# A change to a kernel

A Trainium2 kernel in Tile for eight cores. Each change is traced through the code before it is run; then its result is given, and at the end why.

## The reference

~~~python
import math
import jax, jax.numpy as jnp
from jax import lax
import numpy as np
D_MODEL = 2048
BATCH = 1
SEQ = 256
DEPTH = 2
N_EVEN = (DEPTH + 1) // 2
N_ODD = DEPTH // 2
D_HY = D_MODEL // 2
D_SC = D_MODEL // 2
HY_STREAMS = 3
SC_STREAMS = 3
D_IN = HY_STREAMS * D_HY + SC_STREAMS * D_SC
SHORT_W = 3
FILTER_BANDS = 16
EMB_DIM = 1 + 2 * FILTER_BANDS
FILTER_HIDDEN = 64
DECAY_TARGET = 1e-2
FAST_DECAY_PCT = 0.3
SLOW_DECAY_PCT = 1.5
POOL_WINDOWS = (2, 4, 8, 16)
N_POOL_GROUPS = len(POOL_WINDOWS)
D_POOL_G = D_MODEL // N_POOL_GROUPS
D_FF = 4 * D_MODEL
NORM_EPS = 1e-6
kernel_name = "hybrid_hyena_shortconv_pool_encoder"
def rmsnorm(u, g):
    u32 = u.astype(jnp.float32)
    r = lax.rsqrt(jnp.mean(u32 * u32, axis=-1, keepdims=True) + NORM_EPS)
    return (u32 * r * g.astype(jnp.float32)).astype(u.dtype)
def dwconv3(u, w, b=None):
    up = jnp.pad(u, ((0, 0), (1, 1), (0, 0)))
    y = up[:, :-2] * w[0] + up[:, 1:-1] * w[1] + up[:, 2:] * w[2]
    return y if b is None else y + b
def hyena_filters(L, w1, b1, w2, b2, w3, b3, freq):
    f32 = jnp.float32
    t = jnp.linspace(0.0, 1.0, L, dtype=f32)[:, None]
    w_pos = 2.0 * math.pi * jnp.arange(L, dtype=f32)[:, None] / L
    bands = jnp.linspace(1e-4, FILTER_BANDS - 1, FILTER_BANDS, dtype=f32)[None, :]
    ang = w_pos * bands
    emb = jnp.concatenate([t, jnp.cos(ang), -jnp.sin(ang)], axis=-1)
    fr = freq.astype(f32)
    h = jnp.sin(fr * (emb @ w1.astype(f32) + b1.astype(f32)))
    h = jnp.sin(fr * (h @ w2.astype(f32) + b2.astype(f32)))
    h = h @ w3.astype(f32) + b3.astype(f32)
    max_decay = math.log(DECAY_TARGET) / FAST_DECAY_PCT
    min_decay = math.log(DECAY_TARGET) / SLOW_DECAY_PCT
    deltas = jnp.linspace(min_decay, max_decay, D_HY, dtype=f32)[None, :]
    window = jnp.exp(-t * jnp.abs(deltas))
    return h[:, :D_HY] * window, h[:, D_HY:] * window
def two_sided_fftconv(v, h_fwd, h_bwd, bias):
    L = v.shape[1]
    v32 = v.astype(jnp.float32)
    k = jnp.concatenate([h_fwd, jnp.zeros((1, D_HY), jnp.float32), h_bwd[:0:-1]], axis=0)
    V = jnp.fft.rfft(v32, n=2 * L, axis=1)
    K = jnp.fft.rfft(k, n=2 * L, axis=0)
    y = jnp.fft.irfft(V * K[None], n=2 * L, axis=1)[:, :L]
    return (y + v32 * bias.astype(jnp.float32)).astype(v.dtype)
def hyena_shortconv_mixer(h, w_in, hy_short_w, hy_short_b, f_w1, f_b1, f_w2, f_b2, f_w3, f_b3,
                          freq, hy_bias, sc_conv_w, w_out):
    L = h.shape[1]
    z = h @ w_in
    hy = dwconv3(z[..., :HY_STREAMS * D_HY], hy_short_w, hy_short_b)
    x0, x1, v = jnp.split(hy, HY_STREAMS, axis=-1)
    h_fwd, h_bwd = hyena_filters(L, f_w1, f_b1, f_w2, f_b2, f_w3, f_b3, freq)
    y_a = x0 * two_sided_fftconv(v * x1, h_fwd, h_bwd, hy_bias)
    gb, gc, xv = jnp.split(z[..., HY_STREAMS * D_HY:], SC_STREAMS, axis=-1)
    y_b = gb * dwconv3(gc * xv, sc_conv_w)
    return jnp.concatenate([y_a, y_b], axis=-1) @ w_out
def centred_mean(u, r):
    L = u.shape[1]
    cs = jnp.pad(lax.cumsum(u.astype(jnp.float32), axis=1), ((0, 0), (1, 0), (0, 0)))
    t = jnp.arange(L)
    lo = jnp.maximum(t - r, 0)
    hi = jnp.minimum(t + r + 1, L)
    s = cs[:, hi] - cs[:, lo]
    cnt = (hi - lo).astype(jnp.float32)[None, :, None]
    return (s / cnt).astype(u.dtype)
def pool_mixer(h, pool_w, pool_scale):
    outs = []
    for g, w in enumerate(POOL_WINDOWS):
        u = h[..., g * D_POOL_G:(g + 1) * D_POOL_G]
        d = centred_mean(u, w // 2) - u
        outs.append(d @ pool_w[g])
    return jnp.concatenate(outs, axis=-1) * pool_scale
def setup_float32(seed: int = 0) -> dict:
    key = jax.random.key(0)
    ks = jax.random.split(key, 20)
    nrm = lambda k, shape, s: jax.random.normal(k, shape, jnp.float32) * s
    return {
        "x": nrm(ks[0], (BATCH, SEQ, D_MODEL), 1.0),
        "norm_g": 1.0 + nrm(ks[1], (DEPTH, 4, D_MODEL), 0.05),
        "mix_w_in": nrm(ks[2], (N_EVEN, D_MODEL, D_IN), D_MODEL ** -0.5),
        "hy_short_w": nrm(ks[3], (N_EVEN, SHORT_W, HY_STREAMS * D_HY), SHORT_W ** -0.5),
        "hy_short_b": nrm(ks[4], (N_EVEN, HY_STREAMS * D_HY), 0.02),
        "hy_filt_w1": nrm(ks[5], (N_EVEN, EMB_DIM, FILTER_HIDDEN), EMB_DIM ** -0.5),
        "hy_filt_b1": nrm(ks[6], (N_EVEN, FILTER_HIDDEN), 0.02),
        "hy_filt_w2": nrm(ks[7], (N_EVEN, FILTER_HIDDEN, FILTER_HIDDEN), FILTER_HIDDEN ** -0.5),
        "hy_filt_b2": nrm(ks[8], (N_EVEN, FILTER_HIDDEN), 0.02),
        "hy_filt_w3": nrm(ks[9], (N_EVEN, FILTER_HIDDEN, 2 * D_HY), FILTER_HIDDEN ** -0.5),
        "hy_filt_b3": nrm(ks[10], (N_EVEN, 2 * D_HY), 0.02),
        "hy_freq": 1.0 + nrm(ks[11], (N_EVEN, FILTER_HIDDEN), 0.05),
        "hy_bias": nrm(ks[12], (N_EVEN, D_HY), 0.5),
        "sc_conv_w": nrm(ks[13], (N_EVEN, SHORT_W, D_SC), SHORT_W ** -0.5),
        "mix_w_out": nrm(ks[14], (N_EVEN, D_HY + D_SC, D_MODEL), (D_HY + D_SC) ** -0.5),
        "pool_w": nrm(ks[15], (N_ODD, N_POOL_GROUPS, D_POOL_G, D_POOL_G), D_POOL_G ** -0.5),
        "pool_scale": 1.0 + nrm(ks[16], (N_ODD, D_MODEL), 0.1),
        "mlp_w1": nrm(ks[17], (DEPTH, D_MODEL, D_FF), D_MODEL ** -0.5),
        "mlp_w2": nrm(ks[18], (DEPTH, D_FF, D_MODEL), D_FF ** -0.5),
    }
def reference_float32(x, norm_g, mix_w_in, hy_short_w, hy_short_b, hy_filt_w1, hy_filt_b1, hy_filt_w2,
              hy_filt_b2, hy_filt_w3, hy_filt_b3, hy_freq, hy_bias, sc_conv_w, mix_w_out,
              pool_w, pool_scale, mlp_w1, mlp_w2):
    for i in range(DEPTH):
        g = norm_g[i]
        j = i // 2
        h = rmsnorm(x, g[0])
        if i % 2 == 0:
            m = hyena_shortconv_mixer(h, mix_w_in[j], hy_short_w[j], hy_short_b[j],
                                      hy_filt_w1[j], hy_filt_b1[j], hy_filt_w2[j], hy_filt_b2[j],
                                      hy_filt_w3[j], hy_filt_b3[j], hy_freq[j], hy_bias[j],
                                      sc_conv_w[j], mix_w_out[j])
        else:
            m = pool_mixer(h, pool_w[j], pool_scale[j])
        x = x + rmsnorm(m, g[1])
        h = rmsnorm(x, g[2])
        f = jnp.square(jax.nn.relu(h @ mlp_w1[i])) @ mlp_w2[i]
        x = x + rmsnorm(f, g[3])
    return x
_drawn_inputs = setup_float32
def setup_float32(seed=0):
    import zlib
    import numpy as np
    out = dict(_drawn_inputs(seed))
    spreads = {}
    factors = {}
    for name, (base, spread) in spreads.items():
        noise = np.random.default_rng([zlib.crc32(name.encode()), seed]).standard_normal(out[name].shape)
        drawn = base * np.exp(spread * noise) if base else spread * noise
        out[name] = __import__('jax').numpy.asarray(drawn.astype(out[name].dtype))
    for name, factor in factors.items():
        out[name] = (out[name] * factor).astype(out[name].dtype)
    return out
def setup_inputs():
    return {k: jnp.asarray(v).astype(jnp.bfloat16) for k, v in setup_float32(0).items()}
def reference(**inputs):
    out = reference_float32(**{k: v.astype(jnp.float32) for k, v in inputs.items()})
    return jax.tree.map(lambda v: v.astype(jnp.bfloat16), out)
~~~

## The kernel

This version passes the check below. Parts that the changes do not touch are left out, as marked.

~~~python
import contextlib
import math
import numpy as np
import ml_dtypes
import concourse.bass as bass
from concourse import mybir
BF = mybir.dt.bfloat16
F32 = mybir.dt.float32
ALU = mybir.AluOpType
ACTF = mybir.ActivationFunctionType
AX = mybir.AxisListType
P = 128
D = 2048
# ... lines 14 to 25 stand in the diff
FT = FF // P
EPS = 1e-6
GROUPS = [list(range(NC))]
N3 = "R p f -> S p R f"
# ... lines 30 to 37 left out
def _tables():
# ... lines 39 to 43 left out
    fwd = np.concatenate([cos, sin], axis=1)
    t = np.linspace(0.0, 1.0, L).astype(np.float32).astype(np.float64)
    bands = np.linspace(1e-4, 15.0, 16)
    a = (2.0 * math.pi * np.arange(L) / L)[:, None] * bands[None, :]
    emb = np.concatenate([t[:, None], np.cos(a), -np.sin(a)], axis=1)
    lo = math.log(1e-2) / 1.5
    hi = math.log(1e-2) / 0.3
# ... lines 51 to 75 stand in the diff
    estack = stack.enter_context(contextlib.ExitStack())
    ep = estack.enter_context(tc.sbuf_pool(name="early", bufs=1))
    stack.enter_context(tc.manual_schedule(engines={mybir.EngineType.PE, mybir.EngineType.SP, mybir.EngineType.DVE, mybir.EngineType.Activation}))
    x = ins["x"]
    V, A, G, T = nc.vector, nc.scalar, nc.gpsimd, nc.tensor
    def mm_ps():
        return pp.tile([P, 512], F32, name="mm", tag="mm", bufs=5)
    def tr_ps():
        return pp.tile([P, 1024], BF, name="tr", tag="mm", bufs=5)
    def sm_ps():
        return pp.tile([P, 512], F32, name="sm", tag="sm", bufs=3)
    x_tok = ep.tile([P, 2, D], BF, name="x_tok")
    nc.sync.dma_start(out=x_tok[:, 0, :], in_=x[0, 0:P, :])
# ... lines 89 to 95 stand in the diff
    V.memset(rows[:], 0.0)
    for w in range(3):
        A.dma_start(
            out=rows[3 * w : 3 * w + 3, :],
            in_=ins["hy_short_w"][0, w, :].rearrange("(s c) -> s c", s=3)[:, bass.ds(pid_act * CH, CH)],
# ... lines 101 to 105 left out
    g_rows = ep.tile([P, P], BF, name="g_rows")
    G.dma_start(out=g_rows[:], in_=ins["norm_g"][:, :, :].flatten().rearrange("(r c) -> r c", c=P))
    G.dma_start(out=rows[16:17, 0:64], in_=ins["hy_filt_b1"][:, :])
    G.dma_start(out=rows[17:18, 0:64], in_=ins["hy_filt_b2"][:, :])
    G.dma_start(out=rows[18:19, 0:64], in_=ins["hy_freq"][:, :])
    emb_s = ep.tile([33, L], F32, name="emb_s")
    G.dma_start(out=emb_s[:], in_=emb_d[:, :])
    w1f_b = ep.tile([33, 64], BF, name="w1f_b")
    G.dma_start(out=w1f_b[:], in_=ins["hy_filt_w1"][0, :, :])
    G.dma_start(out=rows[12:15, :], in_=ins["sc_conv_w"][0, :, :])
    G.dma_start(out=rows[32:48, :], in_=ins["pool_scale"][0, :].rearrange("(r c) -> r c", c=P))
    w2f_b = ep.tile([64, 64], BF, name="w2f_b")
    G.dma_start(out=w2f_b[:], in_=ins["hy_filt_w2"][0, :, :])
    bias_row = ep.tile([1, P], BF, name="bias_row")
    G.dma_start(out=bias_row[:], in_=ins["hy_bias"][:, :])
    w1f = ep.tile([33, 64], F32, name="w1f")
    G.tensor_copy(w1f[:], w1f_b[:])
    w2f = ep.tile([64, 64], F32, name="w2f")
    G.tensor_copy(w2f[:], w2f_b[:])
    w3f = ep.tile([65, 2, CH], BF, name="w3f")
# ... lines 126 to 132 stand in the diff
    w_in_src = ins["mix_w_in"][0, :, :].rearrange("(k p) (s c) -> p s k c", p=P, s=6)
    def load_win(s, k0=0, k1=DT):
        nc.sync.dma_start(out=w_in[:, s, k0:k1, :], in_=w_in_src[:, s, k0:k1, bass.ds(pid_sp * CH, CH)])
    load_win(1, 0, 8)
# ... lines 137 to 150 left out
    load_win(0)
    nc.sync.dma_start(out=fwd_s[:], in_=fwd_d[:, :].rearrange("(a p) f -> p a f", p=P))
    load_win(4)
    load_win(5)
# ... lines 155 to 164 stand in the diff
    for q in range(2):
        nc.sync.dma_start(
            out=w_out[:, :, q * DH : (q + 1) * DH],
            in_=ins["mix_w_out"][0, :, q * DH : (q + 1) * DH].rearrange("(h r) c -> r h c", h=2)[
                bass.ds(pid_sp * CH, CH), :, :
            ],
        )
    W1 = [wp.tile([P, DT, FF], BF, name="w1_0", tag="w1"), None]
    W2 = [wp.tile([P, FT, D], BF, name="w2_0"), None]
    poolw = wp.tile([P, 16, 512], BF, name="poolw")
    wq, issued = [], []
    def load_w1(i):
        src = ins["mlp_w1"][i, :, :].rearrange("(k p) c -> p k c", p=P)
# ... lines 178 to 185 left out
    def load_w2(i):
        src = ins["mlp_w2"][i, :, :].rearrange("(k p) c -> p k c", p=P)
# ... lines 188 to 202 left out
    def issue(n, after=None):
        for i in range(n):
            dst, src = wq.pop(0)
            ld = nc.sync.dma_start(out=dst, in_=src)
            if len(issued) > 1:
                behind(ld, issued[-2], "two weight chunks in flight")
            if i == 0 and after is not None:
                behind(ld, after, "weight chunk after an exchange")
            issued.append(ld)
# ... lines 212 to 218 left out
    ones_bf = cp.tile([P, P], BF, name="ones_bf")
# ... lines 220 to 230 left out
    def bcd(v, t):
        return v.unsqueeze(2).to_broadcast([P, DT, t])
    def bct(v, t):
        return v.unsqueeze(1).to_broadcast([P, DT, t])
    g_ps = tr_ps()
    T.transpose(g_ps[:, 0:P], g_rows[:], ident[:])
    gT = cp.tile([P, 8, DT], F32, name="gT")
    V.tensor_copy(gT[:].rearrange("p a b -> p (a b)"), g_ps[:, 0:P])
    ss0 = ep.tile([P, 2], F32, name="ss0")
    scr = ep.tile([P, D], BF, name="scr")
    for t in range(2):
        A.activation(scr[:], x_tok[:, t, :], ACTF.Square, accum_out=ss0[:, t : t + 1])
# ... lines 243 to 248 stand in the diff
            for k in range(4):
                dt = 4 * q + k
                T.transpose(
                    tp[:, k * L + t * P : k * L + (t + 1) * P], x_tok[:, t, dt * P : (dt + 1) * P], ident[:]
# ... lines 253 to 265 left out
    rT = cp.tile([P, P], F32, name="rT")
# ... lines 267 to 281 left out
    g12 = cp.tile([P, 2, DT], F32, name="g12")
# ... lines 283 to 320 left out
    def filt4():
        kps = sm_ps()
        for fi in range(4):
            src = hs if fi < 2 else hd
# ... lines 325 to 429 left out
    tt = TA + TB
    for dt in range(DT):
        T.transpose(xp[:, dt * tt : (dt + 1) * tt], x_own[:, dt * P : (dt + 1) * P], ident[0:tt, 0:tt])
    xv = xp[:, 0 : DT * tt].rearrange("p (d t) -> p d t", d=DT)
    A.copy(x0[0][:], xv[:, :, 0:TA])
# ... lines 435 to 440 stand in the diff
    seq = [(pr, 0, 0), (pr, 1, 1), (pr, 2, 2), (pr, 3, 3), (pi, 0, 2), (pi, 1, 3), (pi, 2, 0), (pi, 3, 1)]
    for j, (src, a, b) in enumerate(seq):
        T.matmul(yps[:, 0:L], src[:, a, :], inv_s[:, b, :], start=(j == 0), stop=(j == 7))
    V.tensor_tensor(yT[:, 0, :], yps[:, 0:L], c0[:], ALU.mult)
    estack.close()
    ap = stack.enter_context(tc.sbuf_pool(name="late", bufs=1, reuse_waits="tile"))
    def a2a(dst, src, stream):
        with tc.collective(replica_groups=GROUPS, shared_outs=[dst], sems=1, stream=stream) as cc:
            (recv,) = cc.sems
            inc = cc.remote_dma_broadcast_einops(dst, src, remote_sem=recv, rearrange="R p S f -> S p R f")
            cc.wait_inc(recv, inc, acquire=[dst])
    def gather(dst, src, stream):
        with tc.collective(replica_groups=GROUPS, shared_outs=[dst], sems=1, stream=stream) as cc:
            (recv,) = cc.sems
            inc = cc.remote_dma_broadcast_einops(dst, src, remote_sem=recv, repeat=N3)
            cc.wait_inc(recv, inc, acquire=[dst])
    def reduce_scatter(dst, src, stream):
        with tc.collective(
            replica_groups=GROUPS, shared_outs=[dst], shared_ins=[src], sems=1, stream=stream
        ) as cc:
            (recv,) = cc.sems
            inc = cc.remote_dma_broadcast_einops(
                dst, src, remote_sem=recv, reduce="R p S f -> S p f", op=ALU.add
            )
            cc.wait_inc(recv, inc, acquire=[dst], acquire_for_writing=[src])
    def fold(recv, width):
        ps = mm_ps()
# ... lines 468 to 478 stand in the diff
        V.reciprocal(dst, dst)
    def slab(name, t, dtype=F32, bufs=1):
        return ap.tile([P, DT, t], dtype, name=name, tag=name, bufs=bufs)
# ... lines 482 to 506 stand in the diff
            if ft % 2 == 0:
                cell["ps"] = mm_ps()
            ps = cell["ps"]
            h = ft % 2
            for k in range(DT):
                mm = T.matmul(
                    ps[:, h * n : (h + 1) * n],
                    w[:, k, ft * P : (ft + 1) * P],
                    X[:, :, k, :],
                    start=(k == 0),
                    stop=(k == DT - 1),
                )
                if k == 0:
                    last["mm"] = mm
            if h == 1:
                rl = ap.tile([P, 2 * n], F32, name="rl", tag="rl", bufs=2)
                A.activation(rl[:], ps[:, 0 : 2 * n], ACTF.Relu)
                A.activation(act[:, ft - 1 : ft + 1, :].rearrange("p a t -> p (a t)"), rl[:], ACTF.Square)
        return [lambda ft=ft: step(ft) for ft in range(FT)]
    def run(steps, hooks=None):
        hooks = dict(hooks or {})
        for i, st in enumerate(steps):
            for fn in hooks.pop(i, ()):
                fn()
            st()
        for i in sorted(hooks):
# ... lines 533 to 540 stand in the diff
    e4 = [None, None]
    st1 = [dict(), dict()]
    def c1_send(h):
        _, t, n = OWN[h]
        d = st1[h]
        d["rv"] = ap.tile([P, NC, DT * t], BF, name=f"rv{h}", tag=f"rv{h}")
        a2a(d["rv"][:], Fb[h][:].rearrange("p s d t -> p s (d t)"), h)
        X1[h] = ap.tile([P, NC, DT, t], BF, name=f"X1_{h}", tag=f"X{h}")
    def c1_norm(h):
        _, t, n = OWN[h]
        d = st1[h]
        mps = fold(d["rv"], DT * t)
        ms = mps[:, 0 : DT * t].rearrange("p (d t) -> p d t", d=DT)
        sq = slab(f"sq{h}", t, BF)
# ... lines 555 to 557 left out
        ssp = sumsq(sq, t)
# ... lines 559 to 561 left out
        xs = slab(f"xs{h}", t, BF)
        d["xs"] = V.tensor_tensor(xs[:], mgg[:], x0g[h][:], ALU.add)
        gather(X1[h][:].rearrange("p r d t -> p r (d t)"), xs[:].rearrange("p d t -> p (d t)"), h)
        mg = slab(f"mg{h}", t)
        V.tensor_tensor(mg[:], ms, bcd(gT[:, 1, :], t), ALU.mult)
# ... lines 567 to 667 stand in the diff
            for c in range(4):
# ... lines 669 to 838 stand in the diff
~~~

## The check

Each version is built for the chip and then run in the instruction-level simulator with its race detector on. The run must end, and the outputs must be finite and agree with the reference within bounds. A version can fail by a data race, a semaphore race, a deadlock, NaN or inf, wrong values, a read of memory that it has not written, or a refusal by the build. The simulator fills memory that was never written with NaN and refuses most reads of bytes that still belong to an earlier tile. Tile gives a tile its slot at its first write; tiles of one tag take their slots in the order in which the code first writes them, while other ready work may be reordered; a deadlock over slots is found when the kernel is built.

## Change 1, to the kernel above

~~~diff
--- before.py
+++ after.py
@@ -14,12 +14,13 @@
 DT = D // P
 L = 256
 NC = 8
-HALO = 8
-TA, TB = 17, 15
+TA, TB = 16, 16
 NA, NB = TA * NC, TB * NC
 OWN = ((0, TA, NA), (NA, TB, NB))
-TQ = 16
-WIN = TQ + 2 * HALO
+T1 = (15, 17)
+S1 = (0, 15 * NC)
+TM = max(T1)
+JL, IL = 6, 3
 DH = 1024
 CH = DH // NC
 FF = 8192 // NC
@@ -51,25 +52,42 @@
     deltas = np.linspace(lo, hi, DH)
     win = np.exp(-t[:, None] * np.abs(deltas)[None, :])
     win = win.reshape(L, NC, CH).transpose(1, 0, 2)
-    cnt = np.zeros((2, NC, 4, TQ))
-    for g, w in enumerate((2, 4, 8, 16)):
-        r = w // 2
-        tt = np.arange(L)
-        c = np.minimum(tt + r + 1, L) - np.maximum(tt - r, 0)
-        cnt[:, :, g, :] = (1.0 / c).reshape(2, NC, TQ)
-    return fwd, emb, win, cnt.transpose(1, 0, 2, 3)
+    band = np.zeros((NC, 8, 16, 2, 3, 3, TM))
+    for c in range(NC):
+        for h in range(2):
+            for o in range(3):
+                for t in range(16):
+                    src = 16 * (c + o - 1 + 7 * h) + 16 * h + t
+                    if not 0 <= src < L:
+                        continue
+                    for q in range(T1[h]):
+                        dst = S1[h] + T1[h] * c + q
+                        for j in range(8):
+                            for i in range(2):
+                                r = 2 ** ((8 * i + j) // 4)
+                                m = 1.0 / (min(dst + r + 1, L) - max(dst - r, 0)) if abs(src - dst) <= r else 0.0
+                                band[c, j, t, h, o, i, q] = m - (1.0 if src == dst else 0.0)
+                            band[c, j, t, h, o, 2, q] = 1.0 if src == dst else 0.0
+    band = band.reshape(NC, P, 18 * TM)
+    jmask = np.repeat(np.eye(8), 16, axis=0)
+    blk = np.tile(np.eye(16), (8, 8))
+    blk17 = np.zeros((P, P))
+    blk17[: JL * T1[1], : JL * T1[1]] = np.tile(np.eye(T1[1]), (JL, JL))
+    return fwd, emb, win, band, jmask, np.concatenate([blk, blk17], axis=1)
 def kernel(tc, ins, outs):
     nc = tc.nc
     bf = ml_dtypes.bfloat16
-    fwd, emb, win, cnt = _tables()
+    fwd, emb, win, band, jmask, blk = _tables()
     fwd_d = nc.inline_tensor(fwd.astype(bf), name="c_fwd")
     emb_d = nc.inline_tensor(np.ascontiguousarray(emb.T).astype(np.float32), name="c_emb")
     win_d = nc.inline_tensor(np.ascontiguousarray(win).astype(bf), name="c_win")
-    cnt_d = nc.inline_tensor(np.ascontiguousarray(cnt).reshape(NC, 8 * TQ).astype(np.float32), name="c_cnt")
+    band_d = nc.inline_tensor(np.ascontiguousarray(band).astype(bf), name="c_band")
+    jm_d = nc.inline_tensor(jmask.astype(bf), name="c_jm")
+    blk_d = nc.inline_tensor(blk.astype(np.float32), name="c_blk")
     ident_d = nc.inline_tensor(np.eye(P).astype(bf), name="c_ident")
     with contextlib.ExitStack() as stack:
-        _emit(tc, nc, ins, outs[0], stack, fwd_d, emb_d, win_d, cnt_d, ident_d)
-def _emit(tc, nc, ins, out, stack, fwd_d, emb_d, win_d, cnt_d, ident_d):
+        _emit(tc, nc, ins, outs[0], stack, fwd_d, emb_d, win_d, band_d, jm_d, blk_d, ident_d)
+def _emit(tc, nc, ins, out, stack, fwd_d, emb_d, win_d, band_d, jm_d, blk_d, ident_d):
     wp = stack.enter_context(tc.sbuf_pool(name="wts", bufs=1))
     cp = stack.enter_context(tc.sbuf_pool(name="cst", bufs=1))
     pp = stack.enter_context(tc.psum_pool(name="ps", bufs=1))
@@ -89,7 +107,7 @@
     nc.sync.dma_start(out=x_tok[:, 1, :], in_=x[0, P:L, :])
     pid_sp = nc.sync.partition_id()
     pid_act = A.partition_id()
-    pid_dve = V.partition_id()
+    pid_pe = T.partition_id()
     ident = cp.tile([P, P], BF, name="ident")
     G.dma_start(out=ident[:], in_=ident_d[:, :])
     rows = ep.tile([P, P], BF, name="rows")
@@ -126,7 +144,9 @@
     win_s = ep.tile([P, 2, CH], BF, name="win_s")
     fwd_s = ep.tile([P, 2, 512], BF, name="fwd_s")
     inv_s = ep.tile([P, 4, L], BF, name="inv_s")
-    cnt_s = cp.tile([P, 2, 4, TQ], F32, name="cnt_s")
+    band_s = ep.tile([P, 18, TM], BF, name="band_s")
+    jm_s = ep.tile([P, 8], BF, name="jm_s")
+    blk_s = cp.tile([P, 2, P], F32, name="blk_s")
     x_own = ep.tile([TA + TB, D], BF, name="x_own")
     wA = wp.tile([P, 8 * D], BF, name="wA", tag="wA")
     w_in = wA[:, 0 : 6 * D].rearrange("p (s k c) -> p s k c", s=6, k=DT)
@@ -155,10 +175,9 @@
     for t0, tn, n in OWN:
         r0_ = 0 if t0 == 0 else TA
         nc.sync.dma_start(out=x_own[r0_ : r0_ + tn, :], in_=x[0, bass.ds(pid_sp * tn + t0, tn), :])
-    nc.sync.dma_start(
-        out=cnt_s[:].rearrange("p a b c -> p (a b c)"),
-        in_=cnt_d[bass.ds(pid_sp, 1), :].to_broadcast([P, 8 * TQ]),
-    )
+    nc.sync.dma_start(out=band_s[:].rearrange("p a t -> p (a t)"), in_=band_d[bass.ds(pid_sp, 1), :, :].rearrange("o p f -> p (o f)"))
+    nc.sync.dma_start(out=jm_s[:], in_=jm_d[:, :])
+    nc.sync.dma_start(out=blk_s[:].rearrange("p a c -> p (a c)"), in_=blk_d[:, :])
     load_win(3, 0, 8)
     load_win(3, 8, DT)
     w_out = wA[:, 6 * D :].rearrange("p (h c) -> p h c", h=2)
@@ -243,6 +262,45 @@
     r0 = ep.tile([P, 2], F32, name="r0")
     A.activation(r0[:], ss0[:], ACTF.Sqrt, bias=eps_t[:], scale=1.0 / D)
     xgT = ep.tile([P, DT, L], BF, name="xgT")
+    ident_f = cp.tile([P, P], F32, name="ident_f")
+    gR3 = cp.tile([P, 2 * P], F32, name="gR3")
+    gR7 = cp.tile([JL * T1[1], IL * P], F32, name="gR7")
+    band = [cp.tile([P, 3, 3, 8, T1[h]], BF, name=f"band{h}") for h in range(2)]
+    def row_gains():
+        A.copy(ident_f[:], ident[:])
+        ps = sm_ps()
+        for i in range(2):
+            q = 3 * DT + 8 * i
+            sel = ep.tile([P, 8, 16], BF, name="sel", tag="sel", bufs=2)
+            G.tensor_copy(sel[:], ident[:, q : q + 8].unsqueeze(2).to_broadcast([P, 8, 16]))
+            T.matmul(
+                ps[:, i * P : (i + 1) * P], sel[:].rearrange("p j t -> p (j t)"), g_rows[:], start=True, stop=True
+            )
+        A.copy(gR3[:], ps[:, 0 : 2 * P])
+        ps = sm_ps()
+        t = T1[1]
+        for i in range(IL):
+            nj = (DT - i + IL - 1) // IL
+            q = 7 * DT + i
+            sel = ep.tile([P, JL, t], BF, name="sel7", tag="sel7", bufs=IL)
+            G.memset(sel[:], 0.0)
+            G.tensor_copy(
+                sel[:, 0:nj, :], ident[:, q : q + IL * (nj - 1) + 1 : IL].unsqueeze(2).to_broadcast([P, nj, t])
+            )
+            T.matmul(
+                ps[0 : JL * t, i * P : (i + 1) * P], sel[:].rearrange("p j t -> p (j t)"), g_rows[:], start=True, stop=True
+            )
+        A.copy(gR7[:], ps[0 : JL * t, 0 : IL * P])
+    def spread_bands():
+        for h in range(2):
+            for o in range(3):
+                k = 9 * h + 3 * o
+                G.tensor_tensor(
+                    band[h][:, o, :, :, :],
+                    band_s[:, k : k + 3, 0 : T1[h]].unsqueeze(2).to_broadcast([P, 3, 8, T1[h]]),
+                    jm_s[:].unsqueeze(1).unsqueeze(3).to_broadcast([P, 3, 8, T1[h]]),
+                    ALU.mult,
+                )
     for q in range(DT // 4):
         tp = tr_ps()
         for t in range(2):
@@ -435,6 +493,8 @@
     A.copy(x0[1][:], xv[:, :, TA:tt])
     for h, (_, tn, _) in enumerate(OWN):
         G.tensor_tensor(x0g[h][:], x0[h][:], bcd(gT[:, 2, :], tn), ALU.mult)
+    row_gains()
+    spread_bands()
     zgb = zstream(3)
     V.tensor_tensor(yT[:, 1, :], zgb[:, 0:L], cbr[:], ALU.mult)
     yps = sm_ps()
@@ -468,11 +528,22 @@
         for r in range(NC):
             T.matmul(ps[:, 0:width], ident[:], recv[:, r, :], start=(r == 0), stop=(r == NC - 1))
         return ps
-    def sumsq(sq, t, tmajor=False):
+    def fold_rows(recv, t):
+        ps = mm_ps()
+        for i in range(2):
+            for r in range(NC):
+                T.matmul(
+                    ps[0 : 8 * t, i * P : (i + 1) * P],
+                    recv[:, r, i * 8 * t : (i + 1) * 8 * t],
+                    ident[:],
+                    start=(r == 0),
+                    stop=(r == NC - 1),
+                )
+        return ps
+    def sumsq(sq, t):
         ps = sm_ps()
         for dt in range(DT):
-            v = sq[:, :, dt] if tmajor else sq[:, dt, :]
-            T.matmul(ps[:, 0:t], ones_bf[:], v, start=(dt == 0), stop=(dt == DT - 1))
+            T.matmul(ps[:, 0:t], ones_bf[:], sq[:, dt, :], start=(dt == 0), stop=(dt == DT - 1))
         return ps
     def rstd(dst, src):
         A.activation(dst, src, ACTF.Sqrt, bias=eps_t[:], scale=1.0 / D)
@@ -482,25 +553,29 @@
     def small(name, t):
         return ap.tile([P, t], F32, name=name, tag=name, bufs=2)
     last = {}
-    def project_steps(w, act, nk, n, t, F, v_evac=False):
+    def project_steps(w, act, nk, n, t, F, v_evac=False, order=None):
         def step(ct):
+            tiles = (ct, ct + 1) if order is None else order[ct : ct + 2]
             ps = mm_ps()
-            for h in range(2):
+            for h, dt in enumerate(tiles):
+                if dt is None:
+                    continue
                 for k in range(nk):
                     T.matmul(
                         ps[:, h * n : (h + 1) * n],
-                        w[:, k, (ct + h) * P : (ct + h + 1) * P],
+                        w[:, k, dt * P : (dt + 1) * P],
                         act(k),
                         start=(k == 0),
                         stop=(k == nk - 1),
                     )
-            src = ps[:, 0 : 2 * n].rearrange("p (a s t) -> p a s t", a=2, s=NC)
-            dst = F[:, :, ct : ct + 2, :].rearrange("p s a t -> p a s t")
+            m = 2 - tiles.count(None)
+            src = ps[:, 0 : m * n].rearrange("p (a s t) -> p a s t", a=m, s=NC)
+            dst = F[:, :, ct : ct + m, :].rearrange("p s a t -> p a s t")
             if v_evac and (ct // 2) % 2 == 0:
                 last["ins"] = V.tensor_copy(dst, src)
             else:
                 last["ins"] = A.copy(dst, src)
-        return [lambda ct=ct: step(ct) for ct in range(0, DT, 2)]
+        return [lambda ct=ct: step(ct) for ct in range(0, len(order or range(DT)), 2)]
     def up_steps(w, X, n, act):
         cell = {}
         def step(ft):
@@ -533,8 +608,8 @@
             for fn in hooks[i]:
                 fn()
     Fb = [None, None]
-    def new_F(h, t):
-        Fb[h] = ap.tile([P, NC, DT, t], BF, name=f"F{h}", tag=f"F{h}")
+    def new_F(h, t, slots=DT):
+        Fb[h] = ap.tile([P, NC, slots, t], BF, name=f"F{h}", tag=f"F{h}")
         return Fb[h]
     X1 = [None, None]
     x1 = [None, None]
@@ -567,101 +642,110 @@
         V.tensor_tensor(mg[:], mg[:], bct(r[:], t), ALU.mult)
         x1[h] = slab(f"x1_{h}", t)
         V.tensor_tensor(x1[h][:], mg[:], x0[h][:], ALU.add)
-    def own_sq(xt, h, t):
-        e4[h] = slab(f"sq{h}", t, BF)
-        A.activation(e4[h][:], xt, ACTF.Square)
-    def own_stats(h, t):
-        ssp = sumsq(e4[h], t)
-        m = small(f"rr{h}", t)
-        V.tensor_scalar(m[:], ssp[:, 0:t], 1.0 / D, EPS, ALU.mult, ALU.add)
-        e4[h] = small(f"e4{h}", t)
-        V.scalar_tensor_tensor(e4[h][:], m[:], EPS, m[:], ALU.mult, ALU.mult)
-    X2 = [
-        cp.tile([P, HALO + NA, DT], BF, name="X2a"),
-        cp.tile([P, 2 * HALO + NB + HALO, DT], BF, name="X2b"),
-    ]
     X3 = [None, None]
     x3 = [None, None]
     st2 = [dict(), dict()]
-    def post_coef(ssp, h, t):
-        c = small(f"cf{h}", t)
-        V.scalar_tensor_tensor(c[:], ssp[:, 0:t], 1.0 / D, e4[h][:], ALU.mult, ALU.add)
-        A.activation(c[:], c[:], ACTF.Sqrt)
-        V.reciprocal(c[:], c[:])
+    XB = [cp.tile([P, NC + 2, 2 * P + 2], BF, name=f"XB{h}") for h in range(2)]
+    def mean_eps2(ss, blk, n, h):
+        ps = sm_ps()
+        T.matmul(ps[0:n, 0:1], blk, ss, start=True, stop=True)
+        m = ap.tile([P, 1], F32, name=f"m{h}", tag=f"m{h}")
+        V.tensor_scalar(m[0:n, :], ps[0:n, 0:1], 1.0 / D, EPS, ALU.mult, ALU.add)
+        e = ap.tile([P, 1], F32, name=f"e{h}", tag=f"e{h}")
+        V.scalar_tensor_tensor(e[0:n, :], m[0:n, :], EPS, m[0:n, :], ALU.mult, ALU.mult)
+        return e
+    def coef(ss, blk, n, e):
+        ps = sm_ps()
+        T.matmul(ps[0:n, 0:1], blk, ss, start=True, stop=True)
+        c = ap.tile([P, 1], F32, name="cf", tag="cf", bufs=2)
+        V.scalar_tensor_tensor(c[0:n, :], ps[0:n, 0:1], 1.0 / D, e[0:n, :], ALU.mult, ALU.add)
+        A.activation(c[0:n, :], c[0:n, :], ACTF.Sqrt)
+        V.reciprocal(c[0:n, :], c[0:n, :])
         return c
+    def one(name):
+        return ap.tile([P, 1], F32, name=name, tag=name, bufs=2)
+    junk = ap.tile([P, IL * P], BF, name="junk", tag="junk")
+    def x1_rows(h):
+        d = st2[h]
+        ps = sm_ps()
+        xf = x1[h][:].rearrange("p d t -> p (d t)")
+        for i in range(2):
+            T.matmul(ps[:, i * P : (i + 1) * P], xf[:, i * P : (i + 1) * P], ident_f[:], start=True, stop=True)
+        ss = one("ssx")
+        A.activation(junk[:, 0 : 2 * P], ps[:, 0 : 2 * P], ACTF.Square, accum_out=ss[:])
+        d["x1R"] = ap.tile([P, 2 * P], F32, name=f"x1R{h}", tag=f"x1R{h}")
+        A.copy(d["x1R"][:], ps[:, 0 : 2 * P])
+        d["ssx"] = ss
+    def x1_stats(h):
+        st2[h]["e"] = mean_eps2(st2[h]["ssx"][:], blk_s[:, 0, :], P, h)
     def c2_send(h):
         _, t, n = OWN[h]
         d = st2[h]
         d["rv"] = ap.tile([P, NC, DT * t], BF, name=f"rv2_{h}", tag=f"rv{h}")
         a2a(d["rv"][:], Fb[h][:].rearrange("p s d t -> p s (d t)"), h)
+    def c2_fold(h):
+        d = st2[h]
+        ps = fold_rows(d["rv"], 16)
+        d["ss"] = one("ss")
+        A.activation(junk[:, 0 : 2 * P], ps[:, 0 : 2 * P], ACTF.Square, accum_out=d["ss"][:])
+        d["fg"] = ap.tile([P, 2 * P], F32, name=f"fg{h}", tag="fg")
+        V.tensor_tensor(d["fg"][:], ps[:, 0 : 2 * P], gR3[:], ALU.mult)
     def c2_x2(h):
-        _, t, n = OWN[h]
-        ps = fold(st2[h]["rv"], DT * t)
-        fs = ps[:, 0 : DT * t].rearrange("p (d t) -> p d t", d=DT)
-        sq = slab(f"sq{h}", t, BF)
-        A.activation(sq[:], fs, ACTF.Square)
-        fg = slab(f"mg{h}", t)
-        V.tensor_tensor(fg[:], fs, bcd(gT[:, 3, :], t), ALU.mult)
-        ssp = sumsq(sq, t)
-        c = post_coef(ssp, h, t)
-        V.tensor_tensor(fg[:], fg[:], bct(c[:], t), ALU.mult)
-        x2 = ap.tile([P, t, DT], BF, name=f"x2_{h}", tag=f"x2_{h}")
-        st2[h]["x2i"] = V.tensor_tensor(x2[:].rearrange("p t d -> p d t"), fg[:], x1[h][:], ALU.add)
-        lo = HALO if h == 0 else 2 * HALO
-        dst = X2[h][:, lo : lo + n, :].rearrange("p (r t) d -> p r (t d)", r=NC)
-        gather(dst, x2[:].rearrange("p t d -> p (t d)"), h)
-    def c2_h(h):
+        d = st2[h]
+        c = coef(d["ss"][:], blk_s[:, 0, :], P, d["e"])
+        xo = ap.tile([P, 2 * P + 2], BF, name=f"xo{h}", tag="xo", bufs=2)
+        V.scalar_tensor_tensor(xo[:, 0 : 2 * P], d["fg"][:], c[:], d["x1R"][:], ALU.mult, ALU.add)
+        d["x2i"] = A.activation(
+            junk[:, 0 : 2 * P], xo[:, 0 : 2 * P], ACTF.Square, accum_out=xo[:, 2 * P :].bitcast(F32)
+        )
+        gather(XB[h][:, 1 : NC + 1, :], xo[:], h)
+    def c2_scale(h):
         d = st2[h]
         if h == 1:
-            V.tensor_copy(X2[1][:, 0 : 2 * HALO, :], X2[0][:, NA - HALO : NA + HALO, :])
-        xw = ap.tile([P, WIN, DT], BF, name=f"xw{h}", tag=f"xw{h}")
-        V.tensor_copy(
-            xw[:].rearrange("p t d -> p (t d)"),
-            X2[h][:].rearrange("p t d -> p (t d)")[:, bass.ds(pid_dve * (TQ * DT), WIN * DT)],
-        )
-        sq = ap.tile([P, WIN, DT], BF, name="sqw", tag="sqw")
-        A.activation(sq[:], xw[:], ACTF.Square)
-        ssp = sumsq(sq, WIN, tmajor=True)
-        rh = small(f"rh{h}", WIN)
-        rstd(rh[:], ssp[:, 0:WIN])
-        hw = ap.tile([P, WIN, DT], F32, name="hw", tag="hw")
-        V.tensor_tensor(hw[:], xw[:], rh[:].unsqueeze(2).to_broadcast([P, WIN, DT]), ALU.mult)
-        s2 = ap.tile([P, WIN, DT], F32, name="s2", tag="s2")
-        s4 = ap.tile([P, WIN, DT], F32, name="s4", tag="s4")
-        W = WIN
-        V.tensor_tensor(s2[:, 0 : W - 1, :], hw[:, 0 : W - 1, :], hw[:, 1:W, :], ALU.add)
-        V.tensor_tensor(s4[:, 0 : W - 3, 4:], s2[:, 0 : W - 3, 4:], s2[:, 2 : W - 1, 4:], ALU.add)
-        cen = ap.tile([P, TQ, DT], F32, name="cen", tag="cen")
-        def centre(g, src, r):
-            V.tensor_tensor(
-                cen[:, :, 4 * g : 4 * g + 4],
-                src[:, HALO - r : HALO - r + TQ, 4 * g : 4 * g + 4],
-                hw[:, HALO + r : HALO + r + TQ, 4 * g : 4 * g + 4],
-                ALU.add,
-            )
-        centre(0, s2, 1)
-        centre(1, s4, 2)
-        V.tensor_tensor(s2[:, 0 : W - 7, 8:], s4[:, 0 : W - 7, 8:], s4[:, 4 : W - 3, 8:], ALU.add)
-        centre(2, s2, 4)
-        V.tensor_tensor(s4[:, 0 : W - 15, 12:], s2[:, 0 : W - 15, 12:], s2[:, 8 : W - 7, 12:], ALU.add)
-        centre(3, s4, 8)
-        ct = slab("ct", TQ)
-        V.tensor_tensor(
-            ct[:].rearrange("p (g e) t -> p g e t", g=4),
-            cen[:].rearrange("p t (g e) -> p g e t", g=4),
-            cnt_s[:, h, :, :].unsqueeze(2).to_broadcast([P, 4, 4, TQ]),
-            ALU.mult,
-        )
-        dT = slab(f"dT{h}", TQ, BF)
-        V.tensor_tensor(dT[:], ct[:], hw[:, HALO : HALO + TQ, :].rearrange("p t d -> p d t"), ALU.subtract)
+            A.copy(XB[1][:, 0, :].bitcast(F32), XB[0][:, NC, :].bitcast(F32))
+        ps = sm_ps()
+        ssw = XB[h][:, bass.ds(pid_pe, 3), 2 * P : 2 * P + 2].bitcast(F32)
+        T.matmul(ps[:, 0:3], blk_s[:, 0, :], ssw, start=True, stop=True)
+        r = ap.tile([P, 3], F32, name="rw", tag="rw", bufs=2)
+        rstd(r[:], ps[:, 0:3])
+        w = ap.tile([P, 3, 2, 8, T1[h]], BF, name="bandr", tag="bandr")
+        for o in range(3):
+            V.tensor_scalar(
+                w[:, o, :, :, :].rearrange("p a j t -> p (a j t)"),
+                band[h][:, o, 0:2, :, :].rearrange("p a j t -> p (a j t)"),
+                r[:, o : o + 1],
+                None,
+                ALU.mult,
+            )
+        d["w"] = w
+    def c2_band(h):
+        d = st2[h]
+        t = T1[h]
+        n = 8 * t
+        def window(rhs):
+            ps = mm_ps()
+            for i in range(2):
+                for o in range(3):
+                    T.matmul(
+                        ps[:, i * n : (i + 1) * n],
+                        XB[h][:, bass.ds(pid_pe + o, 1), i * P : (i + 1) * P],
+                        rhs(o, i),
+                        start=(o == 0),
+                        stop=(o == 2),
+                    )
+            return ps[:, 0 : 2 * n].rearrange("p (d t) -> p d t", d=DT)
+        dps = window(lambda o, i: d["w"][:, o, i, :, :].rearrange("p j t -> p (j t)"))
+        dT = slab(f"dT{h}", t, BF)
+        V.tensor_tensor(dT[:], dps, bcd(gT[:, 4, :], t), ALU.mult)
         d["dT"] = dT
-        x2g = slab(f"x2g{h}", TQ)
-        xc = xw[:, HALO : HALO + TQ, :].rearrange("p t d -> p d t")
-        V.tensor_tensor(x2g[:], xc, bcd(gT[:, 6, :], TQ), ALU.mult)
-        d["x2g"] = x2g
-        d["xc"] = xc
+        xps = window(lambda o, i: band[h][:, o, 2, :, :].rearrange("p j t -> p (j t)"))
+        d["x2"] = slab(f"x2_{h}", t)
+        A.copy(d["x2"][:], xps)
+        d["x2g"] = slab(f"x2g{h}", t)
+        V.tensor_tensor(d["x2g"][:], xps, bcd(gT[:, 6, :], t), ALU.mult)
     def c2_pool(h):
         d = st2[h]
+        t = T1[h]
         dT = d["dT"]
         pm = mm_ps()
         for g in range(4):
@@ -669,170 +753,247 @@
                 ct = 4 * g + c
                 for k in range(4):
                     T.matmul(
-                        pm[:, ct * TQ : (ct + 1) * TQ],
+                        pm[:, ct * t : (ct + 1) * t],
                         poolw[:, 4 * g + k, c * P : (c + 1) * P],
                         dT[:, 4 * g + k, :],
                         start=(k == 0),
                         stop=(k == 3),
                     )
-        ms = slab(f"ms{h}", TQ)
-        V.tensor_tensor(
-            ms[:], pm[:, 0 : DT * TQ].rearrange("p (d t) -> p d t", d=DT), bcd(rT[:, 32:48], TQ), ALU.mult
-        )
+        ms = slab(f"ms{h}", t)
+        V.tensor_tensor(ms[:], pm[:, 0 : DT * t].rearrange("p (d t) -> p d t", d=DT), bcd(rT[:, 32:48], t), ALU.mult)
         d["ms"] = ms
-        sq = slab(f"sqp{h}", TQ, BF)
-        A.activation(sq[:], ms[:], ACTF.Square)
-        d["sq"] = sq
+        d["sq"] = slab(f"sqp{h}", t, BF)
+        A.activation(d["sq"][:], ms[:], ACTF.Square)
+        d["msg"] = slab(f"msg{h}", t)
+        V.tensor_tensor(d["msg"][:], ms[:], bcd(g12[:, 1, :], t), ALU.mult)
     def c2_x3(h):
         d = st2[h]
-        ms = d["ms"]
-        msg = slab(f"msg{h}", TQ)
-        V.tensor_tensor(msg[:], ms[:], bcd(g12[:, 1, :], TQ), ALU.mult)
-        V.tensor_tensor(ms[:], ms[:], bcd(gT[:, 5, :], TQ), ALU.mult)
-        ssp = sumsq(d["sq"], TQ)
-        r = small(f"r{h}", TQ)
-        rstd(r[:], ssp[:, 0:TQ])
-        V.tensor_tensor(msg[:], msg[:], bct(r[:], TQ), ALU.mult)
-        xs = slab(f"xs3_{h}", TQ, BF)
+        t = T1[h]
+        ms, msg = d["ms"], d["msg"]
+        ssp = sumsq(d["sq"], t)
+        r = small(f"r{h}", t)
+        rstd(r[:], ssp[:, 0:t])
+        V.tensor_tensor(msg[:], msg[:], bct(r[:], t), ALU.mult)
+        xs = slab(f"xs{h}", t, BF)
         V.tensor_tensor(xs[:], msg[:], d["x2g"][:], ALU.add)
-        X3[h] = ap.tile([P, NC, DT, TQ], BF, name=f"X3_{h}", tag=f"X{h}")
+        X3[h] = ap.tile([P, NC, DT, t], BF, name=f"X3_{h}", tag=f"X{h}")
         gather(X3[h][:].rearrange("p r d t -> p r (d t)"), xs[:].rearrange("p d t -> p (d t)"), h)
-        V.tensor_tensor(ms[:], ms[:], bct(r[:], TQ), ALU.mult)
-        x3[h] = slab(f"x3_{h}", TQ)
-        V.tensor_tensor(x3[h][:], ms[:], d["xc"], ALU.add)
+        V.tensor_tensor(ms[:], ms[:], bcd(gT[:, 5, :], t), ALU.mult)
+        V.tensor_tensor(ms[:], ms[:], bct(r[:], t), ALU.mult)
+        if h == 0:
+            x3[h] = slab(f"x3_{h}", t)
+            V.tensor_tensor(x3[h][:], ms[:], d["x2"][:], ALU.add)
+            return
+        x3[h] = ap.tile([P, IL, JL, t], F32, name="x3_1", tag="x3_1")
+        V.memset(x3[h][:, :, JL - 1, :], 0.0)
+        q = IL * (JL - 1)
+        V.tensor_tensor(
+            x3[h][:, :, 0 : JL - 1, :].rearrange("p i j t -> p j i t"),
+            ms[:, 0:q, :].rearrange("p (j i) t -> p j i t", i=IL),
+            d["x2"][:, 0:q, :].rearrange("p (j i) t -> p j i t", i=IL),
+            ALU.add,
+        )
+        V.tensor_tensor(x3[h][:, 0, JL - 1, :], ms[:, q, :], d["x2"][:, q, :], ALU.add)
     st3 = [dict(), dict()]
-    def c3_send(h, use_reduce):
-        d = st3[h]
-        src = Fb[h][:].rearrange("p s d t -> p s (d t)")
-        if use_reduce:
-            d["fs"] = slab(f"fs3_{h}", TQ, BF)
-            reduce_scatter(d["fs"][:].rearrange("p d t -> p (d t)"), src, h)
-        else:
-            d["rv"] = ap.tile([P, NC, DT * TQ], BF, name=f"rv3_{h}", tag=f"rv{h}")
-            a2a(d["rv"][:], src, h)
-    def c3_x4(h):
-        d = st3[h]
-        if "fs" in d:
-            fs = d["fs"][:]
-        else:
-            ps = fold(d["rv"], DT * TQ)
-            fs = ps[:, 0 : DT * TQ].rearrange("p (d t) -> p d t", d=DT)
-        sq = slab(f"sqp{h}", TQ, BF)
-        A.activation(sq[:], fs, ACTF.Square)
-        fg = slab(f"msg{h}", TQ)
-        V.tensor_tensor(fg[:], fs, bcd(gT[:, 7, :], TQ), ALU.mult)
-        ssp = sumsq(sq, TQ)
-        c = post_coef(ssp, h, TQ)
-        V.tensor_tensor(fg[:], fg[:], bct(c[:], TQ), ALU.mult)
-        x4 = ap.tile([P, 2, 8, TQ], BF, name=f"x4_{h}", tag="x4", bufs=2)
+    def c3_stats_a():
+        t = T1[0]
+        sq = slab("sqx", t, BF)
+        A.activation(sq[:], x3[0][:], ACTF.Square)
+        st3[0]["sq"] = sq
+    def c3_stats_b():
+        t = T1[0]
+        ssp = sumsq(st3[0]["sq"], t)
+        m = small("m3", t)
+        V.tensor_scalar(m[:], ssp[:, 0:t], 1.0 / D, EPS, ALU.mult, ALU.add)
+        e = small("e3", t)
+        V.scalar_tensor_tensor(e[:], m[:], EPS, m[:], ALU.mult, ALU.mult)
+        st3[0]["e"] = e
+    def c3_send_a():
+        d = st3[0]
+        t = T1[0]
+        d["fs"] = slab("fs3", t, BF)
+        reduce_scatter(
+            d["fs"][:].rearrange("p d t -> p (d t)"), Fb[0][:].rearrange("p s d t -> p s (d t)"), 0
+        )
+    def c3_x4_a():
+        d = st3[0]
+        t = T1[0]
+        sq = slab("sqx", t, BF)
+        A.activation(sq[:], d["fs"][:], ACTF.Square)
+        fg = slab("msg0", t)
+        V.tensor_tensor(fg[:], d["fs"][:], bcd(gT[:, 7, :], t), ALU.mult)
+        d["sq"], d["fg"] = sq, fg
+    def c3_x4_b():
+        d = st3[0]
+        t = T1[0]
+        fg = d["fg"]
+        ssp = sumsq(d["sq"], t)
+        c = small("cf3", t)
+        V.scalar_tensor_tensor(c[:], ssp[:, 0:t], 1.0 / D, d["e"][:], ALU.mult, ALU.add)
+        A.activation(c[:], c[:], ACTF.Sqrt)
+        V.reciprocal(c[:], c[:])
+        V.tensor_tensor(fg[:], fg[:], bct(c[:], t), ALU.mult)
+        x4 = ap.tile([P, 2, 8, t], BF, name="x4", tag="x4")
         V.tensor_tensor(
             x4[:].rearrange("p i j t -> p j i t"),
             fg[:].rearrange("p (j i) t -> p j i t", i=2),
-            x3[h][:].rearrange("p (j i) t -> p j i t", i=2),
+            x3[0][:].rearrange("p (j i) t -> p j i t", i=2),
             ALU.add,
         )
         d["x4"] = x4
-    def c3_out(h):
-        x4 = st3[h]["x4"]
+    def c3_out_a():
+        t = T1[0]
+        x4 = st3[0]["x4"]
         tp = tr_ps()
         for i in range(2):
-            T.transpose(tp[:, i * P : (i + 1) * P], x4[:, i, :, :].rearrange("p j t -> p (j t)"), ident[:])
-        orow = ap.tile([P, 2 * P], BF, name=f"orow{h}", tag="orow", bufs=2)
-        V.tensor_copy(orow[:], tp[:, 0 : 2 * P])
-        gt = ap.tile([P, NC, 2 * P], BF, name=f"gt{h}", tag="gt", bufs=2)
-        gather(gt[:], orow[:], h)
+            T.transpose(tp[0 : 8 * t, i * P : (i + 1) * P], x4[:, i, :, :].rearrange("p j t -> p (j t)"), ident[:])
+        orow = ap.tile([8 * t, 2 * P], BF, name="orow0", tag="orow0")
+        V.tensor_copy(orow[:], tp[0 : 8 * t, 0 : 2 * P])
+        gt = ap.tile([8 * t, NC, 2 * P], BF, name="gt0", tag="X0")
+        gather(gt[:], orow[:], 0)
         for j in range(8):
+            nc.sync.dma_start(
+                out=out[0, 0 : NC * t, j * 256 : (j + 1) * 256].rearrange("(r t) c -> t r c", r=NC),
+                in_=gt[j * t : (j + 1) * t, :, :],
+            )
+    T2 = T1[1]
+    NR = JL * T2
+    x3R = cp.tile([NR, IL * P], F32, name="x3R")
+    def x3_rows():
+        ps = sm_ps()
+        for i in range(IL):
+            T.matmul(
+                ps[0:NR, i * P : (i + 1) * P],
+                x3[1][:, i, :, :].rearrange("p j t -> p (j t)"),
+                ident_f[:],
+                start=True,
+                stop=True,
+            )
+        A.copy(x3R[:], ps[0:NR, 0 : IL * P])
+        st3[1]["ssx"] = one("ssx")
+        A.activation(junk[0:NR, :], x3R[:], ACTF.Square, accum_out=st3[1]["ssx"][0:NR, :])
+    def x3_stats():
+        st3[1]["e"] = mean_eps2(st3[1]["ssx"][0:NR, :], blk_s[0:NR, 1, 0:NR], NR, 1)
+    def c3_tail():
+        d = st3[1]
+        rv = ap.tile([P, NC, IL, JL * T2], BF, name="rv3", tag="rv1")
+        a2a(rv[:].rearrange("p r i c -> p r (i c)"), Fb[1][:].rearrange("p s d t -> p s (d t)"), 1)
+        ps = mm_ps()
+        for i in range(IL):
+            for r in range(NC):
+                T.matmul(
+                    ps[0:NR, i * P : (i + 1) * P], rv[:, r, i, :], ident[:], start=(r == 0), stop=(r == NC - 1)
+                )
+        ss = one("ss")
+        A.activation(junk[0:NR, :], ps[0:NR, 0 : IL * P], ACTF.Square, accum_out=ss[0:NR, :])
+        fg = ap.tile([P, IL * P], F32, name="fg3", tag="fg3")
+        V.tensor_tensor(fg[0:NR, :], ps[0:NR, 0 : IL * P], gR7[:], ALU.mult)
+        c = coef(ss[0:NR, :], blk_s[0:NR, 1, 0:NR], NR, d["e"])
+        orow = ap.tile([NR, IL * P], BF, name="orow1", tag="orow1")
+        V.scalar_tensor_tensor(orow[:], fg[0:NR, :], c[0:NR, :], x3R[:], ALU.mult, ALU.add)
+        gt = ap.tile([NR, NC, IL * P], BF, name="gt1", tag="X0")
+        gather(gt[:], orow[:], 1)
+        for j in range(JL):
+            w = min(IL, DT - IL * j) * P
             eng = nc.sync if j % 2 == 0 else A
             eng.dma_start(
-                out=out[0, h * P : (h + 1) * P, j * 256 : (j + 1) * 256].rearrange("(r t) c -> t r c", r=NC),
-                in_=gt[j * TQ : (j + 1) * TQ, :, :],
+                out=out[0, S1[1] : L, j * IL * P : j * IL * P + w].rearrange("(r t) c -> t r c", r=NC),
+                in_=gt[j * T2 : (j + 1) * T2, :, 0:w],
             )
     for h in range(2):
         t0, t, n = OWN[h]
         F = new_F(h, t)
         run(project_steps(w_out[:, ::-1, :], lambda k, t0=t0, n=n: yT[:, 1 - k, t0 : t0 + n], 2, n, t, F, True))
         c1_send(h)
-        if h == 1:
-            issue(1, last["ins"])
-    V.memset(X2[0][:, 0:HALO, :], 0.0)
-    V.memset(X2[1][:, 2 * HALO + NB :, :], 0.0)
+        issue(1, last["ins"])
+    V.memset(XB[0][:, 0, :], 0.0)
+    V.memset(XB[0][:, NC + 1, :], 0.0)
+    V.memset(XB[1][:, NC + 1, :], 0.0)
     c1_norm(0)
+    issue(1, st1[0]["xs"])
     c1_norm(1)
-    def scale_poolw(q):
-        for k in range(4 * q, 4 * q + 4):
-            V.tensor_scalar(poolw[:, k, :], poolw[:, k, :], gT[:, 4, k : k + 1], None, ALU.mult)
+    issue(len(wq), st1[1]["xs"])
+    act = [None, None]
+    def new_act(h, n):
+        act[h] = ap.tile([P, FT, n], BF, name=f"act{h}", tag=f"act{h}")
+        return act[h]
+    def mlp_half(i, h, t, X, hooks, order=None):
+        n = NC * t
+        a = new_act(h, n)
+        steps = up_steps(W1[i], X, n, a)
+        F = new_F(h, t, len(order or range(DT)))
+        for p, dt in enumerate(order or ()):
+            if dt is None:
+                V.memset(F[:, :, p, :], 0.0)
+        steps += project_steps(W2[i], lambda k: a[:, k, :], FT, n, t, F, order=order)
+        run(steps, hooks)
     def load_w1_1():
         W1[1] = wp.tile([P, DT, FF], BF, name="w1_1", tag="wA")
         load_w1(1)
         issue(len(wq), st2[0]["x2i"])
-    act = [None, None]
-    def new_act(h, n):
-        act[h] = ap.tile([P, FT, n], BF, name=f"act{h}", tag=f"act{h}")
-        return act[h]
-    def mlp_half(i, h, n, t, X, hooks):
-        a = new_act(h, n)
-        steps = up_steps(W1[i], X, n, a)
-        F = new_F(h, t)
-        steps += project_steps(W2[i], lambda k: a[:, k, :], FT, n, t, F)
-        run(steps, hooks)
-    mlp_half(
-        0,
-        0,
-        NA,
-        TA,
-        X1[0],
-        {
-            1: [lambda: issue(len(wq), last["mm"])],
-            3: [lambda: own_sq(x1[0][:], 0, TA), lambda: own_sq(x1[1][:], 1, TB)],
-            4: [lambda: own_stats(0, TA), lambda: own_stats(1, TB)],
-        },
-    )
-    c2_send(0)
     def free_w1():
         W2[1] = wp.tile([P, FT, D], BF, name="w2_1", tag="w1")
         load_w2(1)
         issue(len(wq))
+    def call(f, *a):
+        return lambda: f(*a)
+    mlp_half(
+        0,
+        0,
+        TA,
+        X1[0],
+        {
+            3: [call(x1_rows, 0)],
+            4: [call(x1_stats, 0), call(x1_rows, 1)],
+            5: [call(x1_stats, 1)],
+        },
+    )
+    c2_send(0)
     mlp_half(
         0,
         1,
-        NB,
         TB,
         X1[1],
         {
-            2: [lambda: scale_poolw(0), lambda: scale_poolw(1)],
-            3: [lambda: scale_poolw(2), lambda: scale_poolw(3)],
-            4: [lambda: c2_x2(0), load_w1_1],
+            3: [call(c2_fold, 0)],
+            4: [call(c2_x2, 0), load_w1_1],
+            7: [call(c2_scale, 0)],
             8: [free_w1],
-            9: [lambda: c2_h(0)],
-            14: [lambda: c2_pool(0)],
+            9: [call(c2_band, 0)],
+            10: [call(c2_pool, 0)],
+            12: [call(c2_x3, 0)],
         },
     )
     c2_send(1)
-    c2_x3(0)
     mlp_half(
         1,
         0,
-        P,
-        TQ,
+        T1[0],
         X3[0],
         {
-            1: [lambda: own_sq(x3[0][:], 0, TQ)],
-            2: [lambda: own_stats(0, TQ)],
-            3: [lambda: c2_x2(1)],
-            7: [lambda: c2_h(1)],
-            12: [lambda: c2_pool(1)],
-            14: [lambda: c2_x3(1)],
+            1: [c3_stats_a],
+            2: [c3_stats_b],
+            3: [call(c2_fold, 1)],
+            4: [call(c2_x2, 1)],
+            7: [call(c2_scale, 1)],
+            9: [call(c2_band, 1)],
+            10: [call(c2_pool, 1)],
+            12: [call(c2_x3, 1)],
         },
     )
-    c3_send(0, True)
+    c3_send_a()
     mlp_half(
         1,
         1,
-        P,
-        TQ,
+        T1[1],
         X3[1],
-        {1: [lambda: own_sq(x3[1][:], 1, TQ)], 2: [lambda: own_stats(1, TQ)], 6: [lambda: c3_x4(0)], 8: [lambda: c3_out(0)]},
+        {
+            1: [x3_rows],
+            2: [x3_stats],
+            5: [c3_x4_a],
+            6: [c3_x4_b],
+            8: [c3_out_a],
+        },
+        [IL * j + i if IL * j + i < DT else None for i in range(IL) for j in range(JL)],
     )
-    c3_send(1, False)
-    c3_x4(1)
-    c3_out(1)
+    c3_tail()
~~~

### Trace

1. Hunks in order.
 - Constants: TA,TB = 16,16; T1 = (15,17); S1 = (0,120); TM = 17.
 - `_tables`: band, jmask and blk replace cnt.
 - DMAs: `band_s`, `jm_s`, `blk_s` replace `cnt_s`; `pid_pe` replaces `pid_dve`.
 - `row_gains`/`spread_bands`: new `gR3`, `gR7`, `band`, `ident_f`, tags `sel`, `sel7`.
 - `fold_rows`, `project_steps(order)`, `new_F(slots)`.
 - Layer 0 end: `XB` replaces X2; row-layout x2, with its sum of squares in two bf16 columns.
 - `c2_band`: matmuls replace DVE window sums.
 - c3: reduce-scatter for h=0 at t=15, row tail for h=1 with 18 slots of 17.
 - Main: `issue` moved earlier, hooks moved.

2. Does every pooling window lie in three slots? XB slot s holds tokens 16(s-1) for h=0 and 128+16(s-1) for h=1; the table's `16 * (c + o - 1 + 7 * h) + 16 * h + t` equals this with s=c+o. For h=0, dst is 15c..15c+14 and needs 15c-8..15c+22 inside 16c-16..16c+31: c=0 gives -8..22 in -16..31; c=3 gives 37..67 in 32..79; c=7 gives 97..127 in 96..143. For h=1, dst is 120+17c and onward: c=0 needs 112..144 in 112..159; c=3 needs 163..195 in 160..207; c=7 needs 231..263, clipped at 255, in 224..271. The windows fit, and h=0 never needs a token of the second half with nonzero weight.

3. Who writes all slots of XB? `V.memset(XB[0][:, 0, :], 0.0)`, `XB[0][:, NC + 1, :]` and `XB[1][:, NC + 1, :]` cover three ends; `gather(XB[h][:, 1 : NC + 1, :], xo[:], h)` covers 1..8; slot 0 of XB[1] comes from `A.copy(XB[1][:, 0, :].bitcast(F32), XB[0][:, NC, :].bitcast(F32))`, tokens 112..127, emitted before the first matmul on XB[1]. Core 7 reads slots 7..9, core 0 slots 0..2, inside ten. In a zero slot the sum is 0, so `rstd` yields 1/sqrt(1e-6)=1000, finite, times a zero row.

4. Are the packed sums aligned? A slot is 258 bf16 = 516 bytes; the sum starts at byte 512, a multiple of 4 in every slot. `accum_out=xo[:, 2 * P :].bitcast(F32)` gives [P,1], written before the gather reads all of `xo`. The activation reads columns 0..255 and writes 256..257, so it does not overlap itself. `ssw` has three elements 129 floats apart.

5. Layouts. `fold_rows` takes 128 columns (8 dt × 16 t) as stationary and `ident` as moving, so out partition is 16j+t, column c, dt=8i+j. `x1_rows` gives the same order. `gR3` selects g_rows row 48+8i+j, which is norm index 3. `blk_s[:, 0, :]` = tile(eye(16)) sums over j per token. The band partition order (j,t) and `jmask` agree; the block diagonal keeps j apart, so window output is channel × (j,q). Radius 2**((8i+j)//4) is 1,2,4,8, matching w//2. The bf16 weights 1/cnt-1 lose about 2^-9 relative, comparable with the bf16 activations around them.

6. PSUM. `window` uses 2n ≤ 272 fp32 words, one bank; the i=1 start clears bits only after i=0 has finished. The Trainium skill's PSUM page says a first matmul clears bits, not data, so finished columns survive. `gR7` and `x3_rows` fill 384 words. VectorE reads one PSUM input per instruction (`dps` with gT, `xps` with gT). GpSimd touches only SBUF: `sel`, `band_s`, `jm_s`.

7. Does the padded 18-slot form leave holes? `order` is 0,3,..,15 | 1,4,..,13,None | 2,5,..,14,None; the Nones are positions 11 and 17, always second in a pair, so m=1 and `ps[:, 0 : m * n]` covers only written columns. `V.memset(F[:, :, p, :], 0.0)` fills slots 11 and 17. rv3 receives 306 columns = 3×102. `x3[1]` clears j=5, writes dt 0..14 as (j i), then dt=15 at i=0. gR7's row counts nj are 6,5,5; `sel7` memset makes unused columns zero. All 102 rows are finite, and pads contribute zero squares. Output width for j=5 is one block: columns 1920..2047.

8. Output rows: h=0 writes 0..119 with r=8,t=15; h=1 writes 120..255 with t=17. They are disjoint and complete; the gathered order agrees with dst = S1 + T1·c + q.

9. Can a slot wait cycle arise? Tag X0 runs X1_0, X3_0, gt0, gt1. X3_0 is gathered at hook 12 of layer 0's second half, after X1_0's last matmul in the first half; gt0 comes at hook 8 of the last half, after X3_0's up steps; gt1 follows gt0's stores. Tag F1: the memsets come after `c2_send(1)` and its fold. `bandr`, `fg`, `m1`, `e1`, `msg0`, `sqx` each have the previous reader emitted earlier. `free_w1` at hook 8 follows all eight up steps of W1[0]; `load_w1_1` uses `st2[0]["x2i"]`, set by `c2_x2` just before it in the same hook list.

10. PE order: an up step's open PSUM tile holds one of five `mm` buffers; `c2_fold` at 3 takes a second, `c2_band` two after all up steps. ACT and DVE evacuate in code order, so no wait points forward. `issue(1, st1[0]["xs"])` uses a name set in `c1_norm`. The contents of `wq` are in lines left out, so the count cannot be checked.

11. Removed pieces: `scale_poolw` goes, and `V.tensor_tensor(dT[:], dps, bcd(gT[:, 4, :], t), ALU.mult)` supplies that gain. `own_stats` goes; `mean_eps2` and `c3_stats_b` compute the same EPS·m². `cnt_s` has no remaining reader printed.

12. Space: cst gains about ident_f 512, gR3 1024, gR7 1536, band 4608, XB 10320, x3R 1536, blk_s 1024, less X2 9216 and cnt 512, near 11 KB. The late pool sheds s2, s4, hw, xw, sqw, cen, ct and double gt. The early pool gains roughly 1.8 KB. The total cannot be formed, since early tiles are left out.

13. Builder forms: `rearrange("o p f -> p (o f)")` on a size-one dynamic axis, stepped slicing of `ident`, a register-offset stationary operand and a bitcast after a register slice. Dim 0 still gives the partitions, as the SBUF page of the Trainium skill requires, and sizes are consistent; nothing printed shows a refusal.

14. Weighing: no fault was traced. The riskiest access is the dynamic three-slot read of XB on PE; the memsets, the gather's `acquire=[dst]` and the slot-0 copy close it. Remaining doubt is early-pool space and builder acceptance of the register-offset forms. The forecast is a pass.

Verdict before the run: it passes the check (chance of passing: 77 in 100).

### Result

The version produced NaN or inf.

~~~text
concourse.bass_interp.WorkerFailure: Worker process crashed during simulation: 2 (exit code 1)
Worker 2 raised bass_rust.NonfiniteError: xo0_1232 has 1 nan elements, 0.0030281007751937986%
~~~

## Why change 1 failed

Another version passed the same check. Against the failing version (the hunks that bear on the fault; one other is left out):

~~~diff
--- before.py
+++ after.py
@@ -645,7 +647,7 @@
     X3 = [None, None]
     x3 = [None, None]
     st2 = [dict(), dict()]
-    XB = [cp.tile([P, NC + 2, 2 * P + 2], BF, name=f"XB{h}") for h in range(2)]
+    XB = [cp.tile([P, NC + 2, 2 * P + 1], BF, name=f"XB{h}") for h in range(2)]
     def mean_eps2(ss, blk, n, h):
         ps = sm_ps()
         T.matmul(ps[0:n, 0:1], blk, ss, start=True, stop=True)
@@ -693,19 +695,19 @@
     def c2_x2(h):
         d = st2[h]
         c = coef(d["ss"][:], blk_s[:, 0, :], P, d["e"])
-        xo = ap.tile([P, 2 * P + 2], BF, name=f"xo{h}", tag="xo", bufs=2)
+        xo = ap.tile([P, 2 * P + 1], BF, name=f"xo{h}", tag="xo", bufs=2)
         V.scalar_tensor_tensor(xo[:, 0 : 2 * P], d["fg"][:], c[:], d["x1R"][:], ALU.mult, ALU.add)
-        d["x2i"] = A.activation(
-            junk[:, 0 : 2 * P], xo[:, 0 : 2 * P], ACTF.Square, accum_out=xo[:, 2 * P :].bitcast(F32)
-        )
+        so = one("so")
+        A.activation(junk[:, 0 : 2 * P], xo[:, 0 : 2 * P], ACTF.Square, accum_out=so[:])
+        d["x2i"] = V.tensor_copy(xo[:, 2 * P :], so[:])
         gather(XB[h][:, 1 : NC + 1, :], xo[:], h)
     def c2_scale(h):
         d = st2[h]
         if h == 1:
-            A.copy(XB[1][:, 0, :].bitcast(F32), XB[0][:, NC, :].bitcast(F32))
+            A.copy(XB[1][:, 0, :], XB[0][:, NC, :])
         ps = sm_ps()
-        ssw = XB[h][:, bass.ds(pid_pe, 3), 2 * P : 2 * P + 2].bitcast(F32)
-        T.matmul(ps[:, 0:3], blk_s[:, 0, :], ssw, start=True, stop=True)
+        ssw = XB[h][:, bass.ds(pid_pe, 3), 2 * P]
+        T.matmul(ps[:, 0:3], blk_b[:], ssw, start=True, stop=True)
         r = ap.tile([P, 3], F32, name="rw", tag="rw", bufs=2)
         rstd(r[:], ps[:, 0:3])
         w = ap.tile([P, 3, 2, 8, T1[h]], BF, name="bandr", tag="bandr")
~~~

The message counts 1 NaN at 0.0030281…%, and 1/33024 is that share. 33024 = 128 × 258, so the check read the whole `xo` tile, `[P, 2 * P + 2]`, as bf16. Its last two columns are not bf16 values. `accum_out=xo[:, 2 * P :].bitcast(F32)` puts one fp32 sum of squares there, and `gather(XB[h][:, 1 : NC + 1, :], xo[:], h)` then takes the tile under its bf16 type.

The sum's high half reads as a sane bf16. Its low half holds arbitrary mantissa bits, and 254 of 65536 patterns are bf16 NaNs. With evenly spread bits that is about 0.5 per 128-partition tile and about 8 over 16 tiles (eight cores, two halves), so a hit somewhere was close to certain. Which instruction raised it is not printed; likely the gather, which reads all of `xo` with no bitcast.

The deciding rule, finiteness judged on each operand read, in the dtype of the view through which it is read, comes from the simulator's source, and the message's arithmetic agrees with it. The repair accumulates into fp32 `so` and converts it by `V.tensor_copy(xo[:, 2 * P :], so[:])` into one real bf16 column. That removes the raw halves, at the cost of rounding the sum.

On a chip only the checker objects: the gather moves the bytes without arithmetic, and both `ssw` and the slot-0 `A.copy` view those columns as fp32 again (not run).

The trace in hindsight. Step 4 went wrong. It asked "Are the packed sums aligned?", found byte 512 of a 516-byte slot, and checked that the activation's read and write columns do not overlap. Those counts are right. It then took for granted that a finite fp32 sum stays finite when the tile is seen as bf16, though it had just noted that the gather "reads all of `xo`".

The printed lines were enough to see the raw halves, though the rule that an operand is tested in the dtype of the view through which it is read is not in them. `xo` is declared `BF`, its last two columns are filled through `.bitcast(F32)`, and `gather` is handed `xo[:]` with no bitcast. The low 16 bits of a sum then stand as a bf16 element, with roughly a 1 in 258 chance of NaN in each of 128 partitions.

Step 13 listed a bitcast, that of `ssw` after its register slice, only as a matter of builder acceptance, and step 14 ranked the dynamic read of `XB` as the riskiest access. The trace named no fault at all, so its forecast of a pass in step 14 was false; the counts in its space and window steps hold on recount.

To carry over. When a change packs fp32 bits into columns of a bf16 tile, check how each read and transfer types those columns: a checker that tests finiteness in the dtype of the view being read can, where that view has no bitcast, read the low half of a sound fp32 value as NaN.
